# Differential-attention sub-norm batched per head, its tail deferred into the output projection, and shorter vector-op chains

A Trainium2 kernel in Tile, reviewed for correctness before it was run.

## The reference

~~~python
import math
import jax
import jax.numpy as jnp
from jax import lax
import numpy as np
D_MODEL = 1024
BATCH = 1
SEQ = 1024
DEPTH = 2
N_EVEN = (DEPTH + 1) // 2
N_ODD = DEPTH // 2
Q_BLOCK = 128
RMS_EPS = 1e-6
NEG_INF = -1e30
FOX_HEADS = 8
FOX_HEAD_DIM = 64
FOX_WIDTH = FOX_HEADS * FOX_HEAD_DIM
FORGET_BIAS_MEAN = 3.0
MLA_HEADS = 8
MLA_NOPE_DIM = 64
MLA_ROPE_DIM = 32
MLA_V_DIM = 64
MLA_Q_RANK = 384
MLA_KV_RANK = 256
ROPE_THETA = 10000.0
EVEN_IN_WIDTH = 3 * FOX_WIDTH + FOX_HEADS + MLA_Q_RANK + MLA_KV_RANK + MLA_ROPE_DIM
EVEN_MIX_WIDTH = FOX_WIDTH + MLA_HEADS * MLA_V_DIM
DIFF_HEADS = 8
DIFF_HEAD_DIM = 64
DIFF_V_DIM = 2 * DIFF_HEAD_DIM
ODD_IN_WIDTH = 4 * DIFF_HEADS * DIFF_HEAD_DIM + DIFF_HEADS * DIFF_V_DIM
ODD_MIX_WIDTH = DIFF_HEADS * DIFF_V_DIM
D_FF = 2816
CONV_WIDTH = 3
kernel_name = 'hybrid_fox_mla_diffattn_convffn_trunk'
def _rms_norm(x, g):
    xf = x.astype(jnp.float32)
    y = xf * lax.rsqrt(jnp.mean(xf * xf, axis=-1, keepdims=True) + RMS_EPS)
    return (y * g.astype(jnp.float32)).astype(x.dtype)
def _rope_tables(seq, dim, dtype):
    inv = ROPE_THETA ** (-jnp.arange(0, dim, 2, dtype=jnp.float32) / dim)
    ang = jnp.arange(seq, dtype=jnp.float32)[:, None] * inv[None, :]
    return jnp.cos(ang).astype(dtype), jnp.sin(ang).astype(dtype)
def _apply_rope(x, cos, sin):
    x1, x2 = jnp.split(x, 2, axis=-1)
    return jnp.concatenate([x1 * cos - x2 * sin, x1 * sin + x2 * cos], axis=-1)
def _alibi_slopes(n):
    return 2.0 ** (-8.0 * jnp.arange(1, n + 1, dtype=jnp.float32) / n)
def _causal_mask(s0, seq):
    qpos = s0 + jnp.arange(Q_BLOCK)
    kpos = jnp.arange(seq)
    return qpos[:, None] >= kpos[None, :], (qpos[:, None] - kpos[None, :]).astype(jnp.float32)
def _merge_blocks(o):
    o = jnp.moveaxis(o, 0, 1)
    return o.reshape(o.shape[0], -1, o.shape[3] * o.shape[4])
def _fox_attention(q, k, v, log_f):
    seq, dh = q.shape[1], q.shape[3]
    c = jnp.cumsum(log_f, axis=1).transpose(0, 2, 1)
    scale = dh ** -0.5
    def block(i):
        s0 = i * Q_BLOCK
        qb = lax.dynamic_slice_in_dim(q, s0, Q_BLOCK, axis=1)
        cq = lax.dynamic_slice_in_dim(c, s0, Q_BLOCK, axis=2)
        mask, _ = _causal_mask(s0, seq)
        logits = jnp.einsum('bqhd,bkhd->bhqk', qb, k).astype(jnp.float32) * scale
        logits = logits + cq[..., :, None] - c[..., None, :]
        logits = jnp.where(mask, logits, NEG_INF)
        p = jax.nn.softmax(logits, axis=-1).astype(v.dtype)
        return jnp.einsum('bhqk,bkhd->bqhd', p, v)
    return _merge_blocks(lax.map(block, jnp.arange(seq // Q_BLOCK)))
def _mla_attention(q_nope, q_rope, k_nope, k_rope, v):
    seq = q_nope.shape[1]
    scale = (MLA_NOPE_DIM + MLA_ROPE_DIM) ** -0.5
    def block(i):
        s0 = i * Q_BLOCK
        qn = lax.dynamic_slice_in_dim(q_nope, s0, Q_BLOCK, axis=1)
        qr = lax.dynamic_slice_in_dim(q_rope, s0, Q_BLOCK, axis=1)
        mask, _ = _causal_mask(s0, seq)
        logits = (jnp.einsum('bqhd,bkhd->bhqk', qn, k_nope)
                  + jnp.einsum('bqhr,bkr->bhqk', qr, k_rope)).astype(jnp.float32) * scale
        logits = jnp.where(mask, logits, NEG_INF)
        p = jax.nn.softmax(logits, axis=-1).astype(v.dtype)
        return jnp.einsum('bhqk,bkhd->bqhd', p, v)
    return _merge_blocks(lax.map(block, jnp.arange(seq // Q_BLOCK)))
def _diff_attention(q1, q2, k1, k2, v, lam, slopes):
    seq, dh = q1.shape[1], q1.shape[3]
    scale = dh ** -0.5
    def block(i):
        s0 = i * Q_BLOCK
        q1b = lax.dynamic_slice_in_dim(q1, s0, Q_BLOCK, axis=1)
        q2b = lax.dynamic_slice_in_dim(q2, s0, Q_BLOCK, axis=1)
        mask, dist = _causal_mask(s0, seq)
        alibi = -slopes[:, None, None] * dist[None]
        l1 = jnp.einsum('bqhd,bkhd->bhqk', q1b, k1).astype(jnp.float32) * scale + alibi
        l2 = jnp.einsum('bqhd,bkhd->bhqk', q2b, k2).astype(jnp.float32) * scale + alibi
        p = (jax.nn.softmax(jnp.where(mask, l1, NEG_INF), axis=-1)
             - lam * jax.nn.softmax(jnp.where(mask, l2, NEG_INF), axis=-1)).astype(v.dtype)
        return jnp.einsum('bhqk,bkhd->bqhd', p, v)
    return _merge_blocks(lax.map(block, jnp.arange(seq // Q_BLOCK)))
def _even_mixer(h, w_in, b_forget, q_norm, w_uq, kv_norm, w_ukv, w_out, cos, sin):
    bsz, seq, _ = h.shape
    proj = h @ w_in
    cuts = np.cumsum([FOX_WIDTH, FOX_WIDTH, FOX_WIDTH, FOX_HEADS, MLA_Q_RANK, MLA_KV_RANK]).tolist()
    fq, fk, fv, fg, c_q, c_kv, k_r = jnp.split(proj, cuts, axis=-1)
    shp = (bsz, seq, FOX_HEADS, FOX_HEAD_DIM)
    log_f = jax.nn.log_sigmoid((fg + b_forget).astype(jnp.float32))
    fox_out = _fox_attention(fq.reshape(shp), fk.reshape(shp), fv.reshape(shp), log_f)
    q = (_rms_norm(c_q, q_norm) @ w_uq).reshape(bsz, seq, MLA_HEADS, MLA_NOPE_DIM + MLA_ROPE_DIM)
    q_nope, q_rope = jnp.split(q, [MLA_NOPE_DIM], axis=-1)
    q_rope = _apply_rope(q_rope, cos[:, None, :], sin[:, None, :])
    kv = (_rms_norm(c_kv, kv_norm) @ w_ukv).reshape(bsz, seq, MLA_HEADS, MLA_NOPE_DIM + MLA_V_DIM)
    k_nope, v = jnp.split(kv, [MLA_NOPE_DIM], axis=-1)
    k_rope = _apply_rope(k_r, cos, sin)
    mla_out = _mla_attention(q_nope, q_rope, k_nope, k_rope, v)
    return jnp.concatenate([fox_out, mla_out], axis=-1) @ w_out
def _odd_mixer(h, w_in, lq1, lk1, lq2, lk2, subln, w_out, slopes, lambda_init):
    bsz, seq, _ = h.shape
    qk_w = DIFF_HEADS * 2 * DIFF_HEAD_DIM
    q, k, v = jnp.split(h @ w_in, [qk_w, 2 * qk_w], axis=-1)
    q = q.reshape(bsz, seq, DIFF_HEADS, 2, DIFF_HEAD_DIM)
    k = k.reshape(bsz, seq, DIFF_HEADS, 2, DIFF_HEAD_DIM)
    v = v.reshape(bsz, seq, DIFF_HEADS, DIFF_V_DIM)
    f32 = jnp.float32
    lam = (jnp.exp(jnp.sum(lq1.astype(f32) * lk1.astype(f32)))
           - jnp.exp(jnp.sum(lq2.astype(f32) * lk2.astype(f32))) + lambda_init)
    o = _diff_attention(q[..., 0, :], q[..., 1, :], k[..., 0, :], k[..., 1, :], v, lam, slopes)
    o = o.reshape(bsz, seq, DIFF_HEADS, DIFF_V_DIM)
    o = _rms_norm(o, subln) * (1.0 - lambda_init)
    return o.reshape(bsz, seq, ODD_MIX_WIDTH) @ w_out
def _causal_dwconv(a, w, b):
    seq = a.shape[1]
    ap = jnp.pad(a, ((0, 0), (CONV_WIDTH - 1, 0), (0, 0)))
    out = b
    for tap in range(CONV_WIDTH):
        out = out + ap[:, tap:tap + seq] * w[tap]
    return out
def _conv_ffn(h, w_up, conv_w, conv_b, w_down):
    gate, val = jnp.split(h @ w_up, [D_FF], axis=-1)
    act = jax.nn.gelu(_causal_dwconv(gate, conv_w, conv_b), approximate=True)
    return (act * val) @ w_down
def setup_inputs(seed: int = 0) -> dict:
    key = jax.random.key(seed)
    ks = jax.random.split(key, 23)
    f32 = jnp.float32
    def nrm(k, shape, scale):
        return jax.random.normal(k, shape, f32) * scale
    def gain(k, shape):
        return 1.0 + nrm(k, shape, 0.1)
    return {
        'x': nrm(ks[0], (BATCH, SEQ, D_MODEL), 1.0),
        'norm_mix_pre': gain(ks[1], (DEPTH, D_MODEL)),
        'norm_mix_post': gain(ks[2], (DEPTH, D_MODEL)),
        'norm_ffn_pre': gain(ks[3], (DEPTH, D_MODEL)),
        'norm_ffn_post': gain(ks[4], (DEPTH, D_MODEL)),
        'even_w_in': nrm(ks[5], (N_EVEN, D_MODEL, EVEN_IN_WIDTH), D_MODEL ** -0.5),
        'even_b_forget': FORGET_BIAS_MEAN + nrm(ks[6], (N_EVEN, FOX_HEADS), 0.5),
        'even_q_norm': gain(ks[7], (N_EVEN, MLA_Q_RANK)),
        'even_w_uq': nrm(ks[8], (N_EVEN, MLA_Q_RANK, MLA_HEADS * (MLA_NOPE_DIM + MLA_ROPE_DIM)), MLA_Q_RANK ** -0.5),
        'even_kv_norm': gain(ks[9], (N_EVEN, MLA_KV_RANK)),
        'even_w_ukv': nrm(ks[10], (N_EVEN, MLA_KV_RANK, MLA_HEADS * (MLA_NOPE_DIM + MLA_V_DIM)), MLA_KV_RANK ** -0.5),
        'even_w_out': nrm(ks[11], (N_EVEN, EVEN_MIX_WIDTH, D_MODEL), EVEN_MIX_WIDTH ** -0.5),
        'odd_w_in': nrm(ks[12], (N_ODD, D_MODEL, ODD_IN_WIDTH), D_MODEL ** -0.5),
        'odd_lambda_q1': nrm(ks[13], (N_ODD, DIFF_HEAD_DIM), 0.1),
        'odd_lambda_k1': nrm(ks[14], (N_ODD, DIFF_HEAD_DIM), 0.1),
        'odd_lambda_q2': nrm(ks[15], (N_ODD, DIFF_HEAD_DIM), 0.1),
        'odd_lambda_k2': nrm(ks[16], (N_ODD, DIFF_HEAD_DIM), 0.1),
        'odd_subln': gain(ks[17], (N_ODD, DIFF_V_DIM)),
        'odd_w_out': nrm(ks[18], (N_ODD, ODD_MIX_WIDTH, D_MODEL), ODD_MIX_WIDTH ** -0.5),
        'ffn_w_up': nrm(ks[19], (DEPTH, D_MODEL, 2 * D_FF), D_MODEL ** -0.5),
        'ffn_conv_w': nrm(ks[20], (DEPTH, CONV_WIDTH, D_FF), CONV_WIDTH ** -0.5),
        'ffn_conv_b': nrm(ks[21], (DEPTH, D_FF), 0.02),
        'ffn_w_down': nrm(ks[22], (DEPTH, D_FF, D_MODEL), D_FF ** -0.5),
    }
def reference(x, norm_mix_pre, norm_mix_post, norm_ffn_pre, norm_ffn_post,
              even_w_in, even_b_forget, even_q_norm, even_w_uq, even_kv_norm, even_w_ukv, even_w_out,
              odd_w_in, odd_lambda_q1, odd_lambda_k1, odd_lambda_q2, odd_lambda_k2, odd_subln, odd_w_out,
              ffn_w_up, ffn_conv_w, ffn_conv_b, ffn_w_down):
    cos, sin = _rope_tables(x.shape[1], MLA_ROPE_DIM, x.dtype)
    slopes = _alibi_slopes(DIFF_HEADS)
    for layer in range(DEPTH):
        i = layer // 2
        h = _rms_norm(x, norm_mix_pre[layer])
        if layer % 2 == 0:
            m = _even_mixer(h, even_w_in[i], even_b_forget[i], even_q_norm[i], even_w_uq[i],
                            even_kv_norm[i], even_w_ukv[i], even_w_out[i], cos, sin)
        else:
            lambda_init = 0.8 - 0.6 * math.exp(-0.3 * layer)
            m = _odd_mixer(h, odd_w_in[i], odd_lambda_q1[i], odd_lambda_k1[i], odd_lambda_q2[i],
                           odd_lambda_k2[i], odd_subln[i], odd_w_out[i], slopes, lambda_init)
        x = x + _rms_norm(m, norm_mix_post[layer])
        h = _rms_norm(x, norm_ffn_pre[layer])
        f = _conv_ffn(h, ffn_w_up[layer], ffn_conv_w[layer], ffn_conv_b[layer], ffn_w_down[layer])
        x = x + _rms_norm(f, norm_ffn_post[layer])
    return x
_drawn_inputs = setup_inputs
def setup_inputs(seed=0):
    import zlib
    import numpy as np
    out = dict(_drawn_inputs(seed))
    spreads = {}
    factors = {'odd_lambda_k1': 2.951, 'ffn_conv_b': 3.415, 'odd_lambda_k2': 3.269}
    for name, (base, spread) in spreads.items():
        noise = np.random.default_rng([zlib.crc32(name.encode()), seed]).standard_normal(out[name].shape)
        drawn = base * np.exp(spread * noise) if base else spread * noise
        out[name] = jnp.asarray(drawn.astype(out[name].dtype))
    for name, factor in factors.items():
        out[name] = (out[name] * factor).astype(out[name].dtype)
    return out
~~~

## The kernel before

This version passed the check below.

Parts that the change does not touch are left out, as marked.

~~~python
import math
from contextlib import ExitStack
from itertools import chain
import concourse.bass as bass
import concourse.tile as tile
from concourse import mybir
from concourse.masks import make_identity
from concourse._compat import with_exitstack
F32 = mybir.dt.float32
F32R = mybir.dt.float32r
I32 = mybir.dt.int32
BF16 = mybir.dt.bfloat16
AF = mybir.ActivationFunctionType
ALU = mybir.AluOpType
PSUM = bass.MemoryType.PSUM
DRAM = bass.MemoryType.DRAM
P = 128
S = 1024
D = 1024
KT = 8
FF = 2816
NF = 22
NP = 11
TAIL = 5
FOX_DENSE = (21, 21, 16, 16, 21, 21, 5, 13)
DIFF_DENSE = (29, 31, 28, 32, 30, 30, 28, 25)
GRAIN = 1
LAG = 8
NA = 2
PP = 1
WU = 16
VB = ("mm", "mm", "S", "S") * 2
LV = 1
AH = (1, 1)
VT = "Q"
SB = 4
P2T = "mm"
MLA_DENSE = (8, 8, 6, 6, 6, 7, 18, 18)
HALF = 512
EPS = 1e-6
BIG = 3.0e38
LAMBDA_INIT = 0.8 - 0.6 * math.exp(-0.3)
MLA_SCALE = 96.0 ** -0.5
C_CW = 0
C_CB = 132
C_SUB = 176
C_QN = 177
C_KVN = 180
C_BF = 182
NCOL = 183
# ... lines 51 to 53 left out
def trunk(ctx: ExitStack, tc: tile.TileContext, a: dict):
    nc = tc.nc
    sb = ctx.enter_context(tc.tile_pool(name="sb", bufs=1))
    ps = ctx.enter_context(tc.tile_pool(name="ps", bufs=1, space=PSUM))
    dr = ctx.enter_context(tc.tile_pool(name="dr", bufs=1, space=DRAM))
    BUFS = dict(X=14, Q=18, T=6, raw=2, WL=8)
    SHAPE = dict(X=[P, 4, HALF], Q=[P, HALF], T=[P, 1024], raw=[P, 1024], WL=[P, HALF])
# ... lines 61 to 64 left out
    def buf(tag, name):
        return sb.tile(SHAPE[tag], F32, tag=tag, name=nm(name), bufs=BUFS[tag])
    PB = dict(S=2, mm=2, tr=3, pv=1)
    def bank(tag, n=HALF):
        return ps.tile([P, n], F32, tag=tag, name=nm("ps" + tag), bufs=PB[tag])
    def small(n, tag, bufs=SB):
        return sb.tile([P, n], F32, tag=tag, name=nm(tag), bufs=bufs)
    def ostage(name, n=256, bufs=1):
        return sb.tile([P, n], F32, tag="os" + name, name=nm("os" + name), bufs=bufs)
    ident = sb.tile([P, P], F32, tag="ident", name="ident")
    make_identity(nc, ident)
    ones = sb.tile([P, P], F32, tag="ones", name="ones")
    nc.vector.memset(ones, 1.0)
    epsc = sb.tile([P, 1], F32, tag="eps", name="eps")
    nc.vector.memset(epsc, EPS)
    cols = sb.tile([P, NCOL], F32, tag="cols", name="cols")
    maskd = sb.tile([P, P], F32, tag="maskd", name="maskd")
    warm = sb.tile([P, 1], F32, tag="warm", name="warm")
    nc.scalar.activation(warm, epsc, AF.Sqrt)
    clock = bank("pv", 256)
    for _ in range(WU):
        nc.tensor.matmul(clock[:, :P], ones, ones, start=True, stop=True)
    xd = [a["x"]] + [dr.tile([S, D], F32, tag=f"xd{i}", name=f"xd{i}") for i in range(3)] + [a["out"]]
    cn_d = dr.tile([5, P, S], F32, tag="cn_d", name="cn_d")
    kr_d = dr.tile([2, 32, S], F32, tag="kr_d", name="kr_d")
    cr_d = dr.tile([2, S], F32, tag="cr_d", name="cr_d")
    ck_d = dr.tile([8, S], F32, tag="ck_d", name="ck_d")
    oT_d = [dr.tile([2, 8, P, S], F32, tag=f"oT{i}", name=f"oT{i}") for i in range(2)]
    u_d = [{n: dr.tile([NP, P, HALF], F32, tag=f"u{n}{i}", name=f"u{n}{i}") for n in ("A11", "A12", "A22", "S1", "S2", "S3", "S4")}
# ... lines 94 to 97 left out
    def wload(src, n, tag="WL", cw=HALF, lo_eng=nc.gpsimd):
# ... lines 99 to 101 left out
        for c in range(0, n, cw):
            w = min(cw, n - c)
            hi, lo = buf(tag, "whi"), buf(tag, "wlo")
            split(raw[:, c:c + w], hi[:, :w], lo[:, :w], lo_eng)
            res.append((hi, lo))
        return res
    pace = dict(after=None, last=None, spent=0.0)
    behind = mybir.DependencyInfo(mybir.DependencyClass.NoSync, mybir.DependencyReason.DATA)
    def mm3(out, prods, first, last):
        n = len(prods)
        for j, (l, r) in enumerate(prods):
            ins = nc.tensor.matmul(out, R(l), R(r), start=first and j == 0, stop=last and j == n - 1).ins
            pace["spent"] += r.shape[-1] / 2400.0
            pace["last"] = ins
            if pace["after"] is not None:
                tc.add_manual_dep(ins, pace["after"].name, behind, reason="pace")
                pace["after"] = None
    def hl(w, x):
        (wh, wl), (xh, xl) = w, x
        return [(wh, xh), (wh, xl), (wl, xh)]
    def rstd_col(ss, scale, which):
        v, r, s = (small(1, n + which) for n in ("cv", "rr", "cs"))
        nc.scalar.activation(s, ss, AF.Sqrt, bias=epsc, scale=scale)
        nc.vector.tensor_scalar(v, ss, -0.5 * scale, -0.5 * EPS, ALU.mult, ALU.add)
        nc.vector.reciprocal(r, s)
        nc.vector.scalar_tensor_tensor(v, r, r, v, ALU.mult, ALU.mult)
        nc.vector.scalar_tensor_tensor(r, v, 1.5, r, ALU.add, ALU.mult)
        return r
    def rstd_newton(ss, scale, out, eps=None):
        n = ss.shape[1]
        v = small(8, "rv", 2)[:, :n]
        s = small(8, "rs", 2)[:, :n]
        if eps is None:
            nc.vector.tensor_scalar(v, ss, scale, EPS, ALU.mult, ALU.add)
        else:
            nc.vector.scalar_tensor_tensor(v, ss, scale, eps, ALU.mult, ALU.add)
        nc.vector.tensor_scalar(s.bitcast(I32), v.bitcast(I32), 1, None, ALU.arith_shift_right)
        nc.vector.tensor_scalar(out.bitcast(I32), s.bitcast(I32), -1.0, float(0x5F3759DF), ALU.mult, ALU.add)
        for _ in range(3):
            nc.vector.tensor_tensor(s, out, out, ALU.mult)
            nc.vector.tensor_tensor(s, s, v, ALU.mult)
            nc.vector.tensor_scalar(s, s, -0.5, 1.5, ALU.mult, ALU.add)
            nc.vector.tensor_tensor(out, out, s, ALU.mult)
    def gain_bc(src, t):
        nc.sync.dma_start(t, src.partition_broadcast(P))
        return t
    def xq_pair(tag):
        if tag == "T":
            return buf("T", "xr"), buf("T", "xn")
        xq = buf("X", "xq")
        return tuple(xq[:, 2 * i:2 * i + 2, :].rearrange("p a c -> p (a c)") for i in range(2))
    def x_load(m, xi, xq):
        nc.sync.dma_start(xq[0], xd[xi][m * P:(m + 1) * P, :])
    def post_early(n, src, g_post, junk):
        ss = small(1, "sse", 8)
        nc.scalar.activation(junk, src, AF.Square, accum_out=ss)
        nc.gpsimd.tensor_tensor(src, src, g_post[:, n * HALF:(n + 1) * HALF], ALU.mult)
        return ss
    def post_late(m, n, src, sse, early, g_post, xi, xq, pool, cut=False):
        xr, xn = xq
        cs, ce = (slice(i * HALF, (i + 1) * HALF) for i in (n, 1 - n))
        ss = small(1, "ssl")
        nc.scalar.activation(xn[:, cs], src, AF.Square, accum_out=ss)
        nc.vector.tensor_tensor(ss, ss, sse, ALU.add)
        r = rstd_col(ss, 1.0 / D, "post")
        nc.vector.scalar_tensor_tensor(xn[:, cs], src, r, g_post[:, cs], ALU.mult, ALU.mult)
        (nc.gpsimd if pool else nc.vector).tensor_tensor(xr[:, cs], xr[:, cs], xn[:, cs], ALU.add)
        nc.vector.scalar_tensor_tensor(xr[:, ce], early, r, xr[:, ce], ALU.mult, ALU.add)
        for c in (ce, cs) if cut else (slice(0, D),):
            nc.sync.dma_start(xd[xi + 1][m * P:(m + 1) * P, c], xr[:, c])
    def pre_norm_a(xq, g):
        xr, xn = xq
        ss = small(1, "ss1")
        nc.scalar.activation(xn, xr, AF.Square, accum_out=ss)
        r = rstd_col(ss, 1.0 / D, "pre")
        nc.vector.scalar_tensor_tensor(xn, xr, r, g, ALU.mult, ALU.mult)
    def pre_norm_b(xq, evac):
        xn = xq[1]
        for kg in range(2):
            tp = bank("tr")
            for k in range(4):
                nc.tensor.transpose(tp[:, k * P:(k + 1) * P], xn[:, (kg * 4 + k) * P:(kg * 4 + k + 1) * P], ident)
            evac(kg, tp.rearrange("p (k t) -> p k t", k=4))
    def hT_evac(hT, m):
        half, mo = m // 4, (m % 4) * P
        def go(kg, tv):
            if (half, kg, 0) not in hT:
                for j in range(2):
                    hT[half, kg, j] = buf("X", "hT")
# ... lines 191 to 197 left out
    def projT(w, hT, half, nk=KT, M=P, tag="mm"):
        out = bank(tag)
        for k in range(nk):
            wk = tuple(t[:, (k % 4) * M:(k % 4 + 1) * M] for t in w[k // 4])
            mm3(out[:M], hl(wk, hk(hT, half, k)), k == 0, k == nk - 1)
            if k % GRAIN == GRAIN - 1 and k < nk - 1:
                yield
        return out
    marks, ready = [], set()
    def run(g):
        while True:
            try:
                next(g)
            except StopIteration as e:
                return e.value
# ... lines 213 to 215 left out
    def until(dense, *names):
        while not ready.issuperset(names):
            next(dense)
    def weave(head, dense, budget):
        spent = 0.0
        for part in head:
            marks.append(pace["last"])
            while spent < part * budget:
                t0, last = pace["spent"], pace["last"]
                pace["after"] = marks[-1 - LAG] if len(marks) > LAG else None
                end = next(dense, "end") == "end"
                pace["after"], pace["last"] = None, last
                spent += pace["spent"] - t0
                if end:
                    budget = 0.0
    def qk_pair(res, wq, wk, hT, qscale=0.125, steps=(("q", 1), ("q", 0), ("k", 1), ("k", 0))):
        res += [dict(q={}, x={}, k={}) for _ in range(2)]
        src, scales, w = dict(q=wq, k=wk), dict(q=qscale, k=1.0), {}
        for n, half in steps:
            scale = scales[n]
            if n not in w:
                w[n] = wload(src[n], 1024)
            o = yield from projT(w[n], hT, half)
# ... lines 239 to 243 left out
            res[0][n][half], res[1][n][half] = ta, tb
            for r in res if n == "q" else []:
                x = buf("Q", "qx")
                nc.sync.dma_start(x[0:64], r["q"][half][64:128])
# ... lines 248 to 254 left out
    def scores(prods, i, t, bias, scale=-1.0, diag=None):
        W = (i + 1) * P
        mn = None
        for half in range(0, i // 4 + 1):
            c0, c1 = half * HALF, min(W, (half + 1) * HALF)
            sp = bank("S")
            mm3(sp[:, :c1 - c0], prods(half, c1 - c0), True, True)
            parts = [(c0, c1, bias)]
            if diag is not None and c1 == W:
                parts = [(c0, i * P, bias)] * (c0 < i * P) + [(i * P, W, diag)]
            for d0, d1, bb in parts:
                m2 = small(1, "mn")
                nc.vector.tensor_tensor_reduce(t[:, d0:d1], sp[:, d0 - c0:d1 - c0], bb[:, d0:d1], scale,
                                               BIG if mn is None else mn, ALU.add, ALU.min, m2)
                mn = m2
        return mn
    def softmax_exp(t, W, mn, l=None):
        l = small(1, "l") if l is None else l
        nc.scalar.activation(t[:, :W], t[:, :W], AF.Exp, bias=mn, scale=-1.0, accum_out=l)
        r = small(1, "linv")
        nc.vector.reciprocal(r, l)
        return r
    PTQ = {i: sb.tile([P, HALF], F32, tag=f"pt{i}", name=f"pt{i}") for i in range(2)}
    ptc = [0]
    def pt_slot():
        ptc[0] = (ptc[0] + 1) % 3
        if ptc[0] == 2:
            return PTQ[0], PTQ[1]
        q = PTQ["t"]
        return q[:, 2 * ptc[0], :], q[:, 2 * ptc[0] + 1, :]
    def p_transpose(pts, i0, kb):
        tp = bank("tr")
        first = {}
        c = 0
        for b in (kb, kb + 1):
            for qi in (0, 1):
                if b <= i0 + qi:
                    nc.tensor.transpose(tp[:, c:c + P], pts[qi][:, b * P:(b + 1) * P], ident)
                    first.setdefault(b, (c, qi))
                    c += P
# ... lines 295 to 298 left out
        for b in (kb, kb + 1):
            c0, qi = first[b]
            n = (2 - qi) * P
            out.append((b, ph[:, c0:c0 + n], pl[:, c0:c0 + n], qi * P))
        return out
    def pv64(pts, i0, vcols, up, oT, k, done):
        ov = bank("pv", 256)
        nb = i0 + 2
        for kb in range(0, nb, 2):
            for (b, hi, lo, c0) in p_transpose(pts, i0, kb):
                mm3(ov[:, c0:256], [(vcols(b), hi), (vcols(b), lo)], b == 0, b == nb - 1)
                done += (256 - c0) / 9216
            if kb + 2 < nb:
                yield done
        a0, b0 = (64, 0) if up else (0, 64)
        o = ostage("o", bufs=2)
        h, l = ostage("h"), ostage("l")
        ra, rb = slice(a0, a0 + 64), slice(b0, b0 + 64)
        nc.scalar.copy(o[ra], ov[rb])
# ... lines 318 to 320 left out
        qs = slice(i0 * P, i0 * P + 256)
        nc.sync.dma_start(oT[0, k, ra, qs], h[ra])
        nc.sync.dma_start(oT[1, k, ra, qs], l[ra])
        yield done
        return done
    ones_r = R(ones)
    def wo_load(w_src, k0, n, put):
        res = []
        for k in range(0, 4, 2):
            raw = buf("raw", "woraw")
            nc.sync.dma_start(raw.rearrange("p (k c) -> p k c", k=2),
                              w_src[k0 + k:k0 + k + 2, :, n * HALF:(n + 1) * HALF].rearrange("k p c -> p k c"))
            for i in range(2):
                hi, lo = put(k + i)
                split(raw[:, i * HALF:(i + 1) * HALF], hi, lo, nc.gpsimd if i else nc.vector)
                res.append((hi, lo))
        return res
    def oT_load(oT, kg, m):
        ts = []
        for j in range(2):
            t = buf("WL", "ot")
            nc.sync.dma_start(t.rearrange("p (k c) -> p k c", k=4),
                              oT[j, 4 * kg:4 * kg + 4, :, m * P:(m + 1) * P].rearrange("k p c -> p k c"))
            ts.append(t)
        return ts
    def wo_quads(w_src, k0, n):
        q = [buf("X", "wo") for _ in range(2)]
        return wo_load(w_src, k0, n, lambda k: (q[0][:, k, :], q[1][:, k, :]))
    def out_first(w_src, oT, part):
        w = [wo_quads(w_src, 0, n) for n in range(2)]
        for m in range(7, -1, -1):
            ot = oT_load(oT, 0, m)
            for n in range(2):
                if (m // 4, n) not in part:
                    part[m // 4, n] = buf("X", "opart")
                o = bank("mm")
                for k in range(4):
                    mm3(o, hl(tuple(t[:, k * P:(k + 1) * P] for t in ot), w[n][k]), k == 0, k == 3)
                    if k < 3:
                        yield
                nc.scalar.copy(part[m // 4, n][:, m % 4, :], o)
                yield
    def out_second(w_src, oT, part, fin_0, fin_e, fin_a, fin_b, ahead):
        w = [wo_load(w_src, 4, 0, lambda k: (buf("Q", "woh"), buf("Q", "wol"))), wo_quads(w_src, 4, 1)]
        ot = {m: oT_load(oT, 1, m) for m in (7, 6, 5)}
        fin_0(7)
        for m in range(7, -1, -1):
            if m >= 3:
                ot[m - 3] = oT_load(oT, 1, m - 3)
            if m:
                fin_0(m - 1)
            rows = []
            for n in range(2):
                o = bank("S" if n == 0 else "mm")
                r = part[m // 4, n][:, m % 4, :]
                for k in range(4):
                    mm3(o, hl(tuple(t[:, k * P:(k + 1) * P] for t in ot[m]), w[n][k]), k == 0, k == 3)
                nc.vector.tensor_tensor(r, r, o, ALU.add)
                rows.append(r)
                if n == 0:
                    fin_e(m, 0, r)
            fin_a(m, 1, rows[1], rows[0])
            if m == 0:
                ahead(0)
            if m < 7:
                fin_b(m + 1)
        ahead(1)
        fin_b(0)
    def ffn_in_evac(B, m):
        mo = (m % 4) * P
        def part(n, j=None):
            if n not in B:
                B[n] = [buf("X", n) for _ in range(1 if j is None else 2)]
            return B[n][j or 0][:, :, mo:mo + P]
        def tsplit(n, src):
            hi, lo = part(n, 0), part(n, 1)
            nc.scalar.copy(R(hi), src)
            nc.gpsimd.tensor_tensor(R(lo), src, hi, ALU.subtract)
        def psplit(n, tv):
            hi, lo = part(n, 0), part(n, 1)
            nc.scalar.copy(R(hi), tv)
            nc.vector.tensor_tensor(R(lo), tv, hi, ALU.subtract)
        def go(kg, tv):
            if m >= 4:
                b12 = part("T1f")
                if kg == 0:
                    nc.scalar.copy(b12, tv)
                else:
                    t3 = buf("WL", "t3")
                    t3v = t3.rearrange("p (k t) -> p k t", k=4)
                    nc.vector.tensor_tensor(t3v, tv, b12, ALU.subtract)
                    psplit("B22", tv)
                    tsplit("T3", t3v)
            elif kg == 0:
                t1 = part("T1f")
                nc.vector.tensor_tensor(t1, t1, tv, ALU.subtract)
                psplit("B11", tv)
                tsplit("T1", t1)
            else:
                psplit("B21", tv)
        return go
    def ffn_in_sums(B):
        t2 = B["T1f"][0]
        t4 = [buf("T", "t4f") for _ in range(2)]
        fl = lambda q, c: q[:, 2 * c:2 * c + 2, :].rearrange("p a c -> p (a c)")
        B["T2"] = [buf("X", "T2") for _ in range(2)]
        for c, eng in ((0, nc.vector), (1, nc.gpsimd)):
# ... lines 428 to 438 left out
    def ffn_up(layer, H):
        prepped = {}
        def prep(f):
            rg, rv = buf("raw", "wg"), buf("raw", "wv")
            nc.sync.dma_start(rg, a["ffn_up"][layer, f, 0])
            nc.sync.dma_start(rv, a["ffn_up"][layer, f, 1])
            a11, a12, a21, a22 = rg[:, :HALF], rg[:, HALF:], rv[:, :HALF], rv[:, HALF:]
            s1, s2, s3, s4 = (buf("WL", "s") for _ in range(4))
            A = {}
# ... lines 448 to 471 left out
        def run_a(f):
            A = prepped[f]
            return prod("S", A["S4"], H["B22"]), prod("tr", A["S3"], H["T3"])
        def run_b(f, p3, p7):
            A = prepped.pop(f)
# ... lines 477 to 533 left out
        for i, f in enumerate(order):
# ... lines 535 to 540 left out
            if i + 2 < NF:
                prep(order[i + 2])
    def ffn_down(layer, fin_e, fin_a, fin_b):
        wd = a["ffn_down"][layer]
        t3q = [buf("X", "dT") for _ in range(3)]
# ... lines 546 to 730 left out
    def fox_head(h, r):
# ... lines 732 to 734 left out
        for j in (3, 2, 1, 0):
            pts = []
            for i in (2 * j, 2 * j + 1):
                W = (i + 1) * P
# ... lines 739 to 789 left out
    def mla_v(g):
        wvm = wload(a["ukv_v"][g], 512)
        if True:
            for half in range(2):
                V = buf("X", "Vm")
                vm[g, half] = V
                for mp in range(2):
                    o = bank("mm")
                    for mi in range(2):
                        ms = slice((2 * mp + mi) * P, (2 * mp + mi + 1) * P)
                        for k in range(2):
                            mm3(o[:, mi * 256:(mi + 1) * 256],
                                hl(tuple(M["c"](3 + k, half, j)[:, ms] for j in range(2)),
                                   tuple(t[:, k * 256:(k + 1) * 256] for t in wvm[0])), k == 0, k == 1)
                    for mi in range(2):
# ... lines 805 to 809 left out
    def mla_qk(p):
        res = mqk[p]
        for n, src, k0, nk in (("q", a["uq"][p], 0, 3), ("k", a["ukv_k"][p], 3, 2)):
            w = wload(src, nk * P)[0]
            for half in (1, 0):
                cs = slice(half * HALF, (half + 1) * HALF)
                o = projC(w, half, k0, nk)
                for b, (rs, r0) in enumerate(((slice(0, 64), 64), (slice(64, 128), 32))):
                    t = [buf("Q", "mq") for _ in range(2)]
                    nc.scalar.copy(R(t[0][rs]), o[rs])
                    nc.vector.tensor_tensor(R(t[1][rs]), o[rs], t[0][rs], ALU.subtract)
                    h = 2 * p + b
                    for j in range(2):
                        if b:
                            nc.gpsimd.memset(t[j][0:32], 0.0)
                        if n == "q":
                            for y in range(2):
                                nc.sync.dma_start(t[j][r0 + 16 * y:r0 + 16 * y + 16], M["yr"][y][16 * h:16 * h + 16, 2 * half + j, :])
                        else:
                            nc.sync.dma_start(t[j][r0:r0 + 32], kr_d[j, :, cs])
                    res[b][n][half] = t
# ... lines 831 to 842 left out
    def mla_head(h, r):
        K = 96 if h % 2 == 0 else 128
        done = 0.0
        for j in (3, 2, 1, 0):
            pts = []
            for i in (2 * j, 2 * j + 1):
                W = (i + 1) * P
                t = buf("T", "t")
                qs = slice((i % 4) * P, (i % 4 + 1) * P)
                mn = scores(lambda half, w: hl(tuple(x[:K, qs] for x in r["q"][i // 4]), tuple(x[:K, :w] for x in r["k"][half])),
                            i, t, tmask[:, (7 - i) * P:], -MLA_SCALE)
                li = softmax_exp(t, W, mn)
                nc.gpsimd.tensor_scalar(t[:, :W], t[:, :W], li, 1.0, ALU.mult, ALU.mult)
                pts.append(t)
                done += W / 9216
                yield done
            done = yield from pv64(pts, 2 * j, vblk(vm, h), h % 2, oT_d[0], 4 + h // 2, done)
    part = {}
    dense = chain(named("v1", mla_v(1)), *(named(f"m{p}", mla_qk(p)) for p in range(1, 4)),
                  out_first(a["e_out"], oT_d[0], part))
    ready.add("m0")
    for h in range(8):
        until(dense, f"m{h // 2}", *(["v1"] if h == 4 else []))
        weave(mla_head(h, mqk[h // 2][h % 2]), dense, MLA_DENSE[h])
    def mixer_end(layer, w_src, oT, part):
        B, xqs, sse = {}, {}, {}
        gq = buf("X", "gains").rearrange("p (j a) c -> p j (a c)", j=2)
        gpost = gain_bc(a["g_mix_post"][layer], gq[:, 0, :])
        gpre = gain_bc(a["g_ffn_pre"][layer], gq[:, 1, :])
        def fin_0(m):
            xqs[m] = xq_pair("T")
            x_load(m, 2 * layer, xqs[m])
        def fin_e(m, n, src):
            sse[m] = post_early(n, src, gpost, xqs[m][1][:, :HALF])
        def fin_a(m, n, late, early):
            post_late(m, n, late, sse[m], early, gpost, 2 * layer, xqs[m], PP)
            pre_norm_a(xqs[m], gpre)
        def fin_b(m):
            pre_norm_b(xqs.pop(m), ffn_in_evac(B, m))
        up = ffn_up(layer, B)
        out_second(w_src, oT, part, fin_0, fin_e, fin_a, fin_b, lambda n: next(up))
        ffn_in_sums(B)
        run(up)
    def ffn_end(layer, last):
        hT = {}
        gq = buf("X", "gains").rearrange("p (j a) c -> p j (a c)", j=2)
        gpost = gain_bc(a["g_ffn_post"][layer], gq[:, 0, :])
        gpre = None if last else gain_bc(a["g_mix_pre"][layer + 1], gq[:, 1, :])
        xqs, sse = {}, {}
        def fin_e(m, n, src):
            sse[m] = post_early(n, src, gpost, ostage("o", bufs=2).bitcast(BF16))
        def fin_a(m, n, late, early):
            xqs[m] = xq_pair("X")
            x_load(m, 2 * layer + 1, xqs[m])
            post_late(m, n, late, sse[m], early, gpost, 2 * layer + 1, xqs[m], last, last)
            if not last:
                pre_norm_a(xqs[m], gpre)
        def fin_b(m):
            if not last:
                pre_norm_b(xqs.pop(m), hT_evac(hT, m))
        ffn_down(layer, fin_e, fin_a, fin_b)
        return hT
    run(dense)
    mixer_end(0, a["e_out"], oT_d[0], part)
    hT = ffn_end(0, False)
    lv = buf("T", "lv")
    nc.sync.dma_start(lv[:, 0:256], a["lamv"].partition_broadcast(P))
    ls = sb.tile([P, 4], F32, tag="ls", name="ls")
    for j in range(2):
        nc.vector.tensor_tensor(lv[:, 256 + 64 * j:320 + 64 * j], lv[:, 128 * j:128 * j + 64], lv[:, 128 * j + 64:128 * j + 128], ALU.mult)
        nc.vector.tensor_reduce(ls[:, j:j + 1], lv[:, 256 + 64 * j:320 + 64 * j], mybir.AxisListType.X, ALU.add)
    nc.scalar.activation(ls[:, 0:2], ls[:, 0:2], AF.Exp)
    nc.vector.tensor_tensor(ls[:, 2:3], ls[:, 1:2], ls[:, 0:1], ALU.subtract)
    nc.vector.tensor_scalar(ls[:, 2:3], ls[:, 2:3], -LAMBDA_INIT, None, ALU.add)
    nlam = ls[:, 2:3]
    nc.vector.tensor_scalar(ls[:, 3:4], cols[:, C_SUB:C_SUB + 1], 1.0 - LAMBDA_INIT, None, ALU.mult)
    subg = ls[:, 3:4]
    def diff_v(gr, tag="WL"):
        wv = []
        for kp in range(2):
            wv += wload(a["oin_v"][gr, kp], 1024, tag)
        V = dv[gr]
        for half in (0, 1):
            v = V[half] = buf("X", "vd")
            for mp in range(2):
                o = bank("mm")
                for mi in range(2):
                    ms = slice((2 * mp + mi) * P, (2 * mp + mi + 1) * P)
                    for k in range(KT):
                        wk = tuple(t[:, (k % 2) * 256:(k % 2 + 1) * 256] for t in wv[k // 2])
                        mm3(o[:, mi * 256:(mi + 1) * 256], hl(hk(hT, half, k, ms), wk), k == 0, k == KT - 1)
                        if k % (2 * GRAIN) == 2 * GRAIN - 1 and (mi == 0 or k < KT - 1):
                            yield
                ov = o.rearrange("p (m c) -> p m c", m=2)
                hi, lo = v[:, 2 * mp:2 * mp + 2, 0:256], v[:, 2 * mp:2 * mp + 2, 256:512]
                nc.scalar.copy(R(hi), ov)
                nc.vector.tensor_tensor(R(lo), ov, hi, ALU.subtract)
                if mp:
                    ready.add((gr, half))
                yield
    dv = [{} for _ in range(4)]
    dqk = [[] for _ in range(8)]
    diff_qk = lambda h: qk_pair(dqk[h], a["oin_T"][h], a["oin_T"][8 + h], hT, 0.125 * 2.0 ** (h + 1),
                               *([] if h else [(("q", 0), ("k", 0), ("q", 1), ("k", 1))]))
    def sub_a(h, half, o, l):
        sc = bank(SUBB, 4)
        for c in range(2):
            sq = ostage("hl"[c])
            nc.scalar.activation(sq, o[:, c * 256:(c + 1) * 256], AF.Square)
            for m in range(2):
                nc.tensor.matmul(sc[:, 2 * c + m:2 * c + m + 1], sq[:, m * P:(m + 1) * P], ones[:, 0:1], start=True, stop=True)
        r, rhl = small(8, "r8", 2)[:, :4], small(8, "rhl", 2)
        rh, rl = rhl[:, 0:4], rhl[:, 4:8]
        nc.vector.scalar_tensor_tensor(l, l, EPS, l, ALU.mult, ALU.mult)
        rstd_newton(sc, 1.0 / P, r, l)
        nc.vector.tensor_copy(R(rh), r)
        nc.vector.tensor_tensor(rl, r, rh, ALU.subtract)
        return lambda: sub_b(h, half, o, rh, rl)
    def sub_b(h, half, o, rh, rl):
        eng = nc.vector if h == 7 and LV else nc.gpsimd
        for c in range(2):
            dh, dl = ostage("h"), ostage("l")
            for m in range(2):
                ms, mc = slice(m * P, (m + 1) * P), slice(2 * c + m, 2 * c + m + 1)
                eng.tensor_scalar(R(dh[:, ms]), ident, rh[:, mc], 1.0, ALU.mult, ALU.mult)
                eng.tensor_scalar(R(dl[:, ms]), ident, rl[:, mc], 1.0, ALU.mult, ALU.mult)
            rb = bank(SUBB, 256)
            nc.tensor.matmul(rb, ones_r, R(dh), start=True, stop=False)
            nc.tensor.matmul(rb, ones_r, R(dl), start=False, stop=True)
            oc = o[:, c * 256:(c + 1) * 256]
            nc.vector.scalar_tensor_tensor(oc, oc, subg, rb, ALU.mult, ALU.mult)
            oh, ol = ostage("o", bufs=2), ostage("o", bufs=2)
            split(oc, oh, ol, eng)
            qs = slice(half * HALF + c * 256, half * HALF + (c + 1) * 256)
            nc.sync.dma_start(oT_d[1][0, h, :, qs], oh)
            nc.sync.dma_start(oT_d[1][1, h, :, qs], ol)
    def diff_head(h, maps, V, pend):
        hc = (h % 2) * P
        done, ls = 0.0, {}
        for j in (3, 2, 1, 0):
            i0 = 2 * j
            pts = []
            if j % 2:
                l1 = small(4, "l1")
            for i in (i0, i0 + 1):
                W = (i + 1) * P
                lc = l1[:, i % 4:i % 4 + 1]
                es = []
                for r in maps:
                    t = buf("T", "t")
                    mn = scores(lambda half, w: qk2(r, i, half, w), i, t, dist[:, (7 - i) * P:], -(2.0 ** -(h + 1)))
                    rs = softmax_exp(t, W, mn, None if es else lc)
                    es.append(t)
                    done += W / 18432
                    if len(es) < 2:
                        yield done
                f = small(1, "f")
                nc.vector.scalar_tensor_tensor(f, lc, nlam, rs, ALU.mult, ALU.mult)
                nc.vector.scalar_tensor_tensor(es[0][:, :W], es[1][:, :W], f, es[0][:, :W], ALU.mult, ALU.add)
                pts.append(es[0])
                yield done
            if pend:
                pend.append(pend.pop(0)())
                if pend[-1] is None:
                    pend.pop()
            ov = bank("pv", 256)
            nb = i0 + 2
            for kb in range(0, nb, 2):
                for (b, hi, lo, c0) in p_transpose(pts, i0, kb):
                    v = V[b // 4][:, b % 4, :]
                    mm3(ov[:, c0:256], hl((v[:, hc:hc + P], v[:, 256 + hc:256 + hc + P]), (hi, lo)), b == 0, b == nb - 1)
                    done += (256 - c0) / 9216
                if kb + 2 < nb:
                    yield done
            o = osub[:, j // 2, :]
            nc.scalar.copy(o[:, (j % 2) * 256:(j % 2 + 1) * 256], ov)
            if j % 2 == 0:
                pend.append(lambda h=h, j=j, o=o, l1=l1: sub_a(h, j // 2, o, l1))
            yield done
    values, maps = diff_v(0, VT), diff_qk(0)
    while (0, 0) not in ready:
        next(values)
    while not dqk[0] or 0 not in dqk[0][0]["k"]:
        next(maps)
    run(values)
    run(maps)
    PTQ["t"] = buf("X", "ptq")
    misc = buf("X", "distq")
    dist = misc[:, 0:2, :].rearrange("p a c -> p (a c)")
    osub = misc[:, 2:4, :]
    nc.sync.dma_start(dist, a["dist"])
    pend = []
    SUBB = "tr"
    part = {}
    dense = chain(*(named(f"d{n}", diff_qk(n)) if n < 8 else named(f"v{n - 8}", diff_v(n - 8)) for n in (1, 9, 2, 3, 10, 4, 5, 11, 6, 7)),
                  out_first(a["o_out"], oT_d[1], part))
    ready.update(("d0", "v0"))
    for h in range(8):
        until(dense, f"d{h}", f"v{h // 2}")
        weave(diff_head(h, dqk[h], dv[h // 2], pend), dense, DIFF_DENSE[h])
    pend.pop()()()
    run(dense)
    mixer_end(1, a["o_out"], oT_d[1], part)
    ffn_end(1, True)
def _layout(inp):
    import numpy as np
    f = np.float32
    c = np.ascontiguousarray
    def tiles(w, n, width=128):
        k = w.shape[0] // 128
        return c(w.reshape(k, 128, n, width).transpose(2, 1, 0, 3))
    def rows(w, per):
        k = w.shape[0] // 128
        return c(w.reshape(k // per, per, 128, w.shape[1]).transpose(0, 2, 1, 3))
    o = {}
    o["x"] = c(inp["x"].reshape(S, D))
    for name, src in (("g_mix_pre", "norm_mix_pre"), ("g_mix_post", "norm_mix_post"),
                      ("g_ffn_pre", "norm_ffn_pre"), ("g_ffn_post", "norm_ffn_post")):
# ... lines 1061 to 1073 left out
    o["e_out"] = c(inp["even_w_out"][0]).reshape(8, 128, 1024)
    o["o_out"] = c(inp["odd_w_out"][0]).reshape(8, 128, 1024)
    w = inp["odd_w_in"][0]
    o["oin_T"] = tiles(w[:, :2048], 16).reshape(16, 128, 1024)
    v = w[:, 2048:].reshape(2, 4, 128, 4, 256)
    o["oin_v"] = c(v.transpose(3, 0, 2, 1, 4)).reshape(4, 2, 128, 1024)
    up = inp["ffn_w_up"].reshape(2, 8, 128, 2, NF, 128)
    o["ffn_up"] = c(up.transpose(0, 4, 3, 2, 1, 5)).reshape(2, NF, 2, 128, 1024)
    o["ffn_down"] = c(inp["ffn_w_down"].reshape(2, NF, 128, 1024))
    cols = np.zeros((128, NCOL), f)
# ... lines 1084 to 1090 left out
    o["lamv"] = c(np.concatenate([inp["odd_lambda_q1"][0], inp["odd_lambda_k1"][0], inp["odd_lambda_q2"][0], inp["odd_lambda_k2"][0]]))
    inv = (f(10000.0) ** (-np.arange(0, 32, 2, dtype=f) / f(32))).astype(f)
    ang = (np.arange(S, dtype=f)[:, None] * inv[None, :]).astype(f)
    cos, sin = np.cos(ang).astype(f).T, np.sin(ang).astype(f).T
    o["rope_q"] = c(np.stack([np.tile(cos, (8, 1)), np.tile(sin, (8, 1))]))
    o["rope_k"] = c(np.concatenate([cos, cos, -sin, sin]))
    p_, j_ = np.arange(128)[:, None], np.arange(1024)[None, :]
    dist = (p_ + 896 - j_).astype(f)
    o["tmask"] = np.where(dist >= 0, f(0), f(-1e30)).astype(f)
# ... lines 1100 to 1102 left out
def kernel(**inputs):
# ... lines 1104 to 1111 left out
    for name, arr in lay.items():
        arrays[f"in_{name}_dram"] = arr
        args[name] = nc.dram_tensor(f"in_{name}_dram", arr.shape, _mybir.dt.from_np(arr.dtype), kind="ExternalInput").ap()
    args["out"] = nc.dram_tensor("out_0_dram", (S, D), _mybir.dt.float32, kind="ExternalOutput").ap()
# ... lines 1116 to 1120 left out
~~~

## The change

The change trims vector work in the odd layer. Each Newton step of `rstd_newton` drops from four instructions to three, an unused reciprocal in `softmax_exp` is skipped, and `sub_a` computes the RMS statistics of both 512-token halves of a head in one pass for heads 0 to 6. A single eight-column `l1s` tile per head carries the softmax sums. The sub-norm work still queued after the last head moves into `out_second` through a `rest` callback, so that it overlaps the first row block of the output projection.

~~~diff
--- before.py
+++ after.py
@@ -138,11 +138,10 @@
         nc.vector.tensor_scalar(s.bitcast(I32), v.bitcast(I32), 1, None, ALU.arith_shift_right)
         nc.vector.tensor_scalar(out.bitcast(I32), s.bitcast(I32), -1.0, float(0x5F3759DF), ALU.mult, ALU.add)
         for _ in range(3):
             nc.vector.tensor_tensor(s, out, out, ALU.mult)
-            nc.vector.tensor_tensor(s, s, v, ALU.mult)
-            nc.vector.tensor_scalar(s, s, -0.5, 1.5, ALU.mult, ALU.add)
-            nc.vector.tensor_tensor(out, out, s, ALU.mult)
+            nc.vector.scalar_tensor_tensor(s, s, -0.5, v, ALU.mult, ALU.mult)
+            nc.vector.scalar_tensor_tensor(out, s, 1.5, out, ALU.add, ALU.mult)
     def gain_bc(src, t):
         nc.sync.dma_start(t, src.partition_broadcast(P))
         return t
     def xq_pair(tag):
@@ -268,10 +267,13 @@
                                                BIG if mn is None else mn, ALU.add, ALU.min, m2)
                 mn = m2
         return mn
     def softmax_exp(t, W, mn, l=None):
-        l = small(1, "l") if l is None else l
+        inv = l is None
+        l = small(1, "l") if inv else l
         nc.scalar.activation(t[:, :W], t[:, :W], AF.Exp, bias=mn, scale=-1.0, accum_out=l)
+        if not inv:
+            return None
         r = small(1, "linv")
         nc.vector.reciprocal(r, l)
         return r
     PTQ = {i: sb.tile([P, HALF], F32, tag=f"pt{i}", name=f"pt{i}") for i in range(2)}
@@ -359,14 +361,14 @@
                     if k < 3:
                         yield
                 nc.scalar.copy(part[m // 4, n][:, m % 4, :], o)
                 yield
-    def out_second(w_src, oT, part, fin_0, fin_e, fin_a, fin_b, ahead):
+    def out_second(w_src, oT, part, fin_0, fin_e, fin_a, fin_b, ahead, rest):
         w = [wo_load(w_src, 4, 0, lambda k: (buf("Q", "woh"), buf("Q", "wol"))), wo_quads(w_src, 4, 1)]
         ot = {m: oT_load(oT, 1, m) for m in (7, 6, 5)}
         fin_0(7)
         for m in range(7, -1, -1):
-            if m >= 3:
+            if m >= 3 and m < 7:
                 ot[m - 3] = oT_load(oT, 1, m - 3)
             if m:
                 fin_0(m - 1)
             rows = []
@@ -379,8 +381,12 @@
                 rows.append(r)
                 if n == 0:
                     fin_e(m, 0, r)
             fin_a(m, 1, rows[1], rows[0])
+            if m == 7:
+                if rest:
+                    rest()
+                ot[4] = oT_load(oT, 1, 4)
             if m == 0:
                 ahead(0)
             if m < 7:
                 fin_b(m + 1)
@@ -863,9 +869,9 @@
     ready.add("m0")
     for h in range(8):
         until(dense, f"m{h // 2}", *(["v1"] if h == 4 else []))
         weave(mla_head(h, mqk[h // 2][h % 2]), dense, MLA_DENSE[h])
-    def mixer_end(layer, w_src, oT, part):
+    def mixer_end(layer, w_src, oT, part, rest=None):
         B, xqs, sse = {}, {}, {}
         gq = buf("X", "gains").rearrange("p (j a) c -> p j (a c)", j=2)
         gpost = gain_bc(a["g_mix_post"][layer], gq[:, 0, :])
         gpre = gain_bc(a["g_ffn_pre"][layer], gq[:, 1, :])
@@ -879,9 +885,9 @@
             pre_norm_a(xqs[m], gpre)
         def fin_b(m):
             pre_norm_b(xqs.pop(m), ffn_in_evac(B, m))
         up = ffn_up(layer, B)
-        out_second(w_src, oT, part, fin_0, fin_e, fin_a, fin_b, lambda n: next(up))
+        out_second(w_src, oT, part, fin_0, fin_e, fin_a, fin_b, lambda n: next(up), rest)
         ffn_in_sums(B)
         run(up)
     def ffn_end(layer, last):
         hT = {}
@@ -943,22 +949,27 @@
     dv = [{} for _ in range(4)]
     dqk = [[] for _ in range(8)]
     diff_qk = lambda h: qk_pair(dqk[h], a["oin_T"][h], a["oin_T"][8 + h], hT, 0.125 * 2.0 ** (h + 1),
                                *([] if h else [(("q", 0), ("k", 0), ("q", 1), ("k", 1))]))
-    def sub_a(h, half, o, l):
-        sc = bank(SUBB, 4)
-        for c in range(2):
-            sq = ostage("hl"[c])
-            nc.scalar.activation(sq, o[:, c * 256:(c + 1) * 256], AF.Square)
-            for m in range(2):
-                nc.tensor.matmul(sc[:, 2 * c + m:2 * c + m + 1], sq[:, m * P:(m + 1) * P], ones[:, 0:1], start=True, stop=True)
-        r, rhl = small(8, "r8", 2)[:, :4], small(8, "rhl", 2)
-        rh, rl = rhl[:, 0:4], rhl[:, 4:8]
+    def sub_a(h, halves, l):
+        n = len(halves)
+        sc = bank(SUBB, 4 * n)
+        for i, half in enumerate(halves):
+            for c in range(2):
+                sq = ostage("hl"[c])
+                nc.scalar.activation(sq, osub[:, half, c * 256:(c + 1) * 256], AF.Square)
+                for m in range(2):
+                    b = 4 * i + 2 * c + m
+                    nc.tensor.matmul(sc[:, b:b + 1], sq[:, m * P:(m + 1) * P], ones[:, 0:1], start=True, stop=True)
+        r, rhl = small(8, "r8", 2)[:, :4 * n], small(16, "rhl", 2)
+        rh, rl = rhl[:, :4 * n], rhl[:, 8:8 + 4 * n]
+        l = l[:, 4 * halves[0]:4 * halves[0] + 4 * n]
         nc.vector.scalar_tensor_tensor(l, l, EPS, l, ALU.mult, ALU.mult)
         rstd_newton(sc, 1.0 / P, r, l)
         nc.vector.tensor_copy(R(rh), r)
         nc.vector.tensor_tensor(rl, r, rh, ALU.subtract)
-        return lambda: sub_b(h, half, o, rh, rl)
+        return [lambda i=i, half=half: sub_b(h, half, osub[:, half, :], rh[:, 4 * i:4 * i + 4], rl[:, 4 * i:4 * i + 4])
+                for i, half in enumerate(halves)]
     def sub_b(h, half, o, rh, rl):
         eng = nc.vector if h == 7 and LV else nc.gpsimd
         for c in range(2):
             dh, dl = ostage("h"), ostage("l")
@@ -977,17 +988,15 @@
             nc.sync.dma_start(oT_d[1][0, h, :, qs], oh)
             nc.sync.dma_start(oT_d[1][1, h, :, qs], ol)
     def diff_head(h, maps, V, pend):
         hc = (h % 2) * P
-        done, ls = 0.0, {}
+        done, l1s = 0.0, small(8, "l1", 2)
         for j in (3, 2, 1, 0):
             i0 = 2 * j
             pts = []
-            if j % 2:
-                l1 = small(4, "l1")
             for i in (i0, i0 + 1):
                 W = (i + 1) * P
-                lc = l1[:, i % 4:i % 4 + 1]
+                lc = l1s[:, i:i + 1]
                 es = []
                 for r in maps:
                     t = buf("T", "t")
                     mn = scores(lambda half, w: qk2(r, i, half, w), i, t, dist[:, (7 - i) * P:], -(2.0 ** -(h + 1)))
@@ -996,16 +1005,14 @@
                     done += W / 18432
                     if len(es) < 2:
                         yield done
                 f = small(1, "f")
-                nc.vector.scalar_tensor_tensor(f, lc, nlam, rs, ALU.mult, ALU.mult)
+                nc.vector.tensor_scalar(f, rs, lc, nlam, ALU.mult, ALU.mult)
                 nc.vector.scalar_tensor_tensor(es[0][:, :W], es[1][:, :W], f, es[0][:, :W], ALU.mult, ALU.add)
                 pts.append(es[0])
                 yield done
             if pend:
-                pend.append(pend.pop(0)())
-                if pend[-1] is None:
-                    pend.pop()
+                pend[:0] = pend.pop(0)() or []
             ov = bank("pv", 256)
             nb = i0 + 2
             for kb in range(0, nb, 2):
                 for (b, hi, lo, c0) in p_transpose(pts, i0, kb):
@@ -1015,10 +1022,12 @@
                 if kb + 2 < nb:
                     yield done
             o = osub[:, j // 2, :]
             nc.scalar.copy(o[:, (j % 2) * 256:(j % 2 + 1) * 256], ov)
-            if j % 2 == 0:
-                pend.append(lambda h=h, j=j, o=o, l1=l1: sub_a(h, j // 2, o, l1))
+            if h == 7 and j % 2 == 0:
+                pend.append(lambda half=j // 2: sub_a(h, [half], l1s))
+            elif j == 0:
+                pend.append(lambda: sub_a(h, [0, 1], l1s))
             yield done
     values, maps = diff_v(0, VT), diff_qk(0)
     while (0, 0) not in ready:
         next(values)
@@ -1039,11 +1048,13 @@
     ready.update(("d0", "v0"))
     for h in range(8):
         until(dense, f"d{h}", f"v{h // 2}")
         weave(diff_head(h, dqk[h], dv[h // 2], pend), dense, DIFF_DENSE[h])
-    pend.pop()()()
+    def rest():
+        while pend:
+            pend[:0] = pend.pop(0)() or []
     run(dense)
-    mixer_end(1, a["o_out"], oT_d[1], part)
+    mixer_end(1, a["o_out"], oT_d[1], part, rest)
     ffn_end(1, True)
 def _layout(inp):
     import numpy as np
     f = np.float32
~~~

## The check

The check is the build for the chip, then a run in the instruction-level simulator with its race detector on. The run must end, and the outputs must be finite and agree with the reference within bounds. The ways it can end:

A. it passes
B. a data race: two accesses to the same memory (SBUF, PSUM or DRAM) that nothing orders, a PSUM bank conflict among them
C. a semaphore race: a wait that different increments can meet, or an increment or clear that is not ordered with a wait and can change what the wait sees
D. deadlock or hang: instructions wait on each other for ever, whether the build finds the cycle, the simulator stops, or the run times out
E. NaN or inf turns up in an output or on the way
F. wrong values: finite, but they differ from the reference by more than the check allows
G. a read of memory that was never written or still holds another tile's data, or an access out of bounds
H. the build refuses the kernel: no space, an operand or instruction that the hardware rules do not allow, or a check of the builder such as low-precision accumulation
I. the chip stops the program with an error

## The review, before the run

**Small edits, checked safe**
- Newton step: `s = (s * -0.5) * v`, then `out = (s + 1.5) * out`. This is the same formula as before. With n = 8, the `rv`, `rs` and `r8` tiles are exactly wide enough.
- `softmax_exp`: only the first map passes `lc`, and its return value is overwritten. The second map passes `None`, so `rs` is a real reciprocal. The shown MLA call passes no `l`.
- `tensor_scalar(f, rs, lc, nlam, ...)`: two fp32 [P,1] scalars, which is legal.
- `sub_a` columns: `4*i + 2*c + m` equals the query block index less `4*halves[0]`, which matches the `l1s` slice for both [0,1] and single-half calls. `rh` and `rl` in the 16-wide tile do not overlap.
- `l1` with two slots: head h's tile is last used by `sub_a` in head h+1, before head h+2 writes. No deadlock.
- X slots: `misc` now lives until `rest()`. Beside it are four `part`, one gains and two `wo` tiles, about 8 of 14. WL peaks at 8 with `ot[4]`. SBUF growth is a few dozen bytes at most.
- `rest()` takes "tr" banks while nothing else holds one. Its stores precede the `ot[4]` load in program order, so Tile orders them.

**The `pend` queue, trip by trip**

Each trip of j pops one entry. `sub_a` now yields two `sub_b` entries.

Heads 1 to 6:
- j=3 runs the previous head's `sub_a`, leaving [B half 0, B half 1].
- j=2 runs B half 0.
- j=1 runs B half 1.

But `osub` is still one buffer of two halves. `nc.scalar.copy(o[:, (j % 2) * 256:...], ov)` with `o = osub[:, j // 2, :]` overwrites half 1 at the end of j=3 and of j=2. So B half 1 of head h normalises head h+1's data with head h's `rh`, and stores it as head h. It also rescales `osub` in place before head h+1's own `sub_a`. Tile keeps this program order, so it is not a race. The values are wrong for tokens 512 to 1023.

Head 7:
- Start: [A6].
- j=3: [B6h0, B6h1].
- j=2: runs B6h0, then appends A7(1), giving [B6h1, A7(1)].
- j=1: runs B6h1, leaving [A7(1)].
- j=0: runs A7(1), then appends A7(0), giving [B7h1, A7(0)].

The old code ran B7h1 inside head 7 and drained the rest before `mixer_end`. Now B7h1 is left to `rest()`.

`out_second` begins with `ot = {m: oT_load(oT, 1, m) for m in (7, 6, 5)}`. That reads `oT_d[1][j, 4:8, :, 640:1024]`, head 7 included. Head 7's columns 512:1024 are written only by B7h1, and `rest()` runs after m=7's matmuls and `fin_a`. Tile can only order the later store behind the load. `oT_d[1]` has its own DRAM tag and its head-7 slab has no earlier writer, so the simulator supplies NaN.

The k=3 matmul brings that slab into rows 640 to 1023. `nc.vector.tensor_tensor(r, r, o, ALU.add)` carries NaN into `post_early`, the residual and the FFN block sums. Only `ot[4]` was moved behind `rest()`; 7, 6 and 5 were not.

**Which shows first**

The `osub` overwrite is finite and would appear only in the final comparison. The unwritten DRAM read puts NaN in the pipeline during the run, and in the output at the latest. The tool may name it as an unwritten read instead, so G stays close. Nothing suggests that the build refuses the kernel.

The place that deserves the least trust is the early `oT_load` of blocks 7, 6 and 5 against the deferred `rest()`.

A 2%, B 2%, C 1%, D 3%, E 51%, F 13%, G 26%, H 1%, I 1%

Forecast: E

## The result

The version produced NaN or inf.

~~~text
NonfiniteError: oT1_101 has 16384 nan elements, 25%
~~~

## The repair

A later version passed the same check. Against the failing version:

~~~diff
--- before.py
+++ after.py
@@ -962,19 +962,19 @@
                     nc.tensor.matmul(sc[:, b:b + 1], sq[:, m * P:(m + 1) * P], ones[:, 0:1], start=True, stop=True)
         r, rhl = small(8, "r8", 2)[:, :4 * n], small(16, "rhl", 2)
         rh, rl = rhl[:, :4 * n], rhl[:, 8:8 + 4 * n]
         l = l[:, 4 * halves[0]:4 * halves[0] + 4 * n]
         nc.vector.scalar_tensor_tensor(l, l, EPS, l, ALU.mult, ALU.mult)
         rstd_newton(sc, 1.0 / P, r, l)
         nc.vector.tensor_copy(R(rh), r)
         nc.vector.tensor_tensor(rl, r, rh, ALU.subtract)
         return [lambda i=i, half=half: sub_b(h, half, osub[:, half, :], rh[:, 4 * i:4 * i + 4], rl[:, 4 * i:4 * i + 4])
-                for i, half in enumerate(halves)]
+                for i, half in reversed(list(enumerate(halves)))]
     def sub_b(h, half, o, rh, rl):
         eng = nc.vector if h == 7 and LV else nc.gpsimd
         for c in range(2):
             dh, dl = ostage("h"), ostage("l")
             for m in range(2):
                 ms, mc = slice(m * P, (m + 1) * P), slice(2 * c + m, 2 * c + m + 1)
                 eng.tensor_scalar(R(dh[:, ms]), ident, rh[:, mc], 1.0, ALU.mult, ALU.mult)
                 eng.tensor_scalar(R(dl[:, ms]), ident, rl[:, mc], 1.0, ALU.mult, ALU.mult)
             rb = bank(SUBB, 256)
@@ -1009,18 +1009,20 @@
                 nc.vector.tensor_scalar(f, rs, lc, nlam, ALU.mult, ALU.mult)
                 nc.vector.scalar_tensor_tensor(es[0][:, :W], es[1][:, :W], f, es[0][:, :W], ALU.mult, ALU.add)
                 pts.append(es[0])
                 yield done
             if pend:
                 pend[:0] = pend.pop(0)() or []
             ov = bank("pv", 256)
             nb = i0 + 2
             for kb in range(0, nb, 2):
+                if j == 3 and kb == 4 and pend:
+                    pend.pop(0)()
                 for (b, hi, lo, c0) in p_transpose(pts, i0, kb):
                     v = V[b // 4][:, b % 4, :]
                     mm3(ov[:, c0:256], hl((v[:, hc:hc + P], v[:, 256 + hc:256 + hc + P]), (hi, lo)), b == 0, b == nb - 1)
                     done += (256 - c0) / 9216
                 if kb + 2 < nb:
                     yield done
             o = osub[:, j // 2, :]
             nc.scalar.copy(o[:, (j % 2) * 256:(j % 2 + 1) * 256], ov)
             if h == 7 and j % 2 == 0:
~~~

## Which parts matter

Each of these was run through the same check:

- only the part of the repair at lines 971 to 971 (from `for i, half in enumerate(halves)]`) of the failing version: produced NaN or inf, as before
- only the part of the repair at lines 1018 to 1018 (from `for (b, hi, lo, c0) in p_transpose(pts, i0, kb):`) of the failing version: gave wrong values ("output 0 (1, 1024, 1024): relative error 3.769e-01 (under 2e-2 is asked for); farthest at (0, 807, 193): 1.234092354774475 for -7.179845809936523")

## Why

The message concerns `oT_d[1]`, the DRAM tile named `oT1`. `oT_load` reads `oT[j, 4 * kg:4 * kg + 4, :, m * P:(m + 1) * P]`, which is 4 × 128 × 128 = 65536 elements. The 16384 NaN elements are 25% of that: one head's 128 × 128 block out of four, not written before the load.

That head is 7, by counting the queue. Write A for a `sub_a` entry, B for a `sub_b` entry, and h0 or h1 for the half. Each trip of `j` pops one entry at `pend[:0] = pend.pop(0)() or []`. A batched A now puts two B entries in the queue.

Head 7 begins with [A6]:
- j=3: A6 runs, leaving [B6h0, B6h1].
- j=2: B6h0 runs and A7(1) is appended, leaving [B6h1, A7(1)].
- j=1: B6h1 runs, leaving [A7(1)].
- j=0: A7(1) runs and A7(0) is appended, leaving [B7h1, A7(0)].

B7h1 is the only writer of head 7's columns 512 to 1023, and it now runs only in `rest()`. But `out_second` first does `ot = {m: oT_load(oT, 1, m) for m in (7, 6, 5)}`, which reads columns 640 to 1023 of heads 4 to 7. `rest()` is called later, after `fin_a` of m=7. In program order the load precedes the store, so dependency tracking can only hold the store back. The version before ran B7h1 inside head 7.

The same shifted queue causes a second fault, which the NaN hid. `osub` is one buffer of two halves. In the next head, `nc.scalar.copy(o[:, (j % 2) * 256:(j % 2 + 1) * 256], ov)` overwrites half 1 columns 256:512 at the end of j=3, and 0:256 at the end of j=2. Bh1 of the previous head runs at j=1, so it normalises the new head's data and stores it as the old head's. It also rescales the new data in place.

**The repair.** The lines `if j == 3 and kb == 4 and pend:` and `pend.pop(0)()` give j=3 a second pop. Head 7 then goes as follows:
- j=3 runs A6 and one B6.
- j=2 runs the other B6 and appends A7(1).
- j=1 runs A7(1).
- j=0 runs B7h1 and appends A7(0).

Only A7(0) is left for `rest()`, and it leads to columns 0 to 511. Those are loaded after `rest()`. This part alone removed the NaN.

Alone, it gave wrong values. With the order [Bh0, Bh1], the extra pop takes Bh0, and Bh1 runs at j=2, after the j=3 copy has replaced half 1 columns 256:512. Those are tokens 768 to 1023, and the farthest error lies at token 807.

The line with `reversed(list(enumerate(halves)))` puts Bh1 first. The extra pop then runs it before the j=3 copy, and Bh0 runs at j=2, before the j=1 copy touches half 0.

Reversal alone kept the NaN: head 7 still ends with [B7h1, A7(0)]. By the code, its Bh1 would also still run after the j=3 copy; the NaN stopped that run first.

So both parts are needed, and together they cure both faults rather than silence the check. The repaired version, which passed, keeps the change's Newton steps, skipped reciprocal, `l1s` tile and late `ot[4]` load.

The evidence does not settle which of blocks 7, 6 or 5, or which of the two `j` planes, the tool met first. It also does not show the size of the `osub` error in the failing version itself.

## On a chip

By the code, yes: the loads of blocks 7, 6 and 5 come before the stores of head 7's second half, so a chip would multiply whatever that DRAM held, and the `osub` overwrite would corrupt heads 0 to 6 as well. What stale DRAM holds on a chip is not shown, and nothing shown says that the chip would report an error.

## The review in hindsight

The review named the cause and chose the right letter. The deciding step was counting the queue through head 7 down to "giving [B7h1, A7(0)]", then setting that against the early load: "Only `ot[4]` was moved behind `rest()`; 7, 6 and 5 were not." The 25% in the message is the head-7 slab that it named.

It also found the `osub` overwrite, which the run of the extra pop alone exposed as wrong values. It ranked the two correctly: the unwritten DRAM shows before a finite error can.

It expected the NaN to travel through the k=3 matmul. The tool named the DRAM tile `oT1` itself, and reported it as NaN elements, not as the unwritten read for which the review kept G close. The review has no real flaw.

## What to carry to other kernels

When a change makes one deferred step return more follow-up steps, count the queue at a fixed number of pops per trip, through the last head as well as a middle one. For each leftover entry, find the first load of what it writes; if that load comes earlier in program order, dependency tracking preserves the wrong order. Also check the trip on which each deferred step runs against the next overwrite of the buffer that it reads. One queue shift can break both, and the first failure can hide the second.
